# Hybrid attention, linear-recurrence and mixture-of-experts network forward pass

A Trainium2 kernel in raw Bass, and a series of changes to it. Each change is traced through the code, then its result is given.

The kernel keeps activations, constants and scratch in a few large SBUF buffers (`XS`, `HN`, `CAT`, `BIG`, `SM1`, `MISC`, `STAT`), and all matmul results go through eight PSUM banks cut from `PS`. Python code fills one instruction list per engine queue, and `together` interleaves generators at build time by the numbers that they yield. Each `do` adds one semaphore increment to its instruction and returns a token of semaphore and count, and later instructions wait on such tokens. `take`, `fr` and `free` hand out PSUM banks with the token of the last reader, while `load_chunk` streams weights into ring slots that matmuls release through `rel`. Attention layers run as two interleaved streams; a recurrent and gated-linear-attention layer, an expert layer and a final gated projection follow.

## The inputs

The reference program's inputs, by name, type and shape:

~~~text
x: float32 [1, 256, 1024]
c: float32 [1, 1024]
ctx: float32 [1, 256, 1024]
c_ctx: float32 [1024]
w_ada: float32 [2, 1024, 6144]
b_ada: float32 [2, 6144]
g_pre_mix: float32 [2, 1024]
w_in: float32 [2, 1024, 1536]
sink: float32 [2, 8]
w_sgu: float32 [2, 4, 128, 128]
b_sgu: float32 [2, 4, 128]
g_sgu: float32 [2, 4, 64]
g_mix: float32 [2, 1024]
w_out: float32 [2, 1024, 1024]
g_post_mix: float32 [2, 1024]
g_pre_ff: float32 [2, 1024]
w_ff1: float32 [2, 1024, 4096]
w_ff2: float32 [2, 4096, 1024]
g_post_ff: float32 [2, 1024]
p_2: float32 [1, 1, 256, 256]
w_in_2: float32 [1, 1024, 7184]
conv_w_2: float32 [1, 4, 1024]
conv_b_2: float32 [1, 1024]
lru_w_r_2: float32 [1, 8, 128, 128]
lru_b_r_2: float32 [1, 1024]
lru_w_i_2: float32 [1, 8, 128, 128]
lru_b_i_2: float32 [1, 1024]
lru_lambda_2: float32 [1, 1024]
gla_w_gate_2: float32 [1, 16, 512]
gla_b_gate_2: float32 [1, 512]
gla_norm_g_2: float32 [1, 256]
w_out_2: float32 [1, 1024, 1024]
ln1_g_2: float32 [1, 1024]
ln1_b_2: float32 [1, 1024]
w_router_2: float32 [1, 1024, 32]
b_router_2: float32 [1, 32]
w_up_2: float32 [1, 32, 1024, 2048]
b_up_2: float32 [1, 32, 2048]
w_down_2: float32 [1, 32, 1024, 1024]
b_down_2: float32 [1, 32, 1024]
ln2_g_2: float32 [1, 1024]
ln2_b_2: float32 [1, 1024]
w_ple_2: float32 [1, 256, 1024]
w_ple_gate_2: float32 [1, 1024, 1024]
b_ple_gate_2: float32 [1, 1024]
~~~

## The kernel

This version passes the check below. Parts that the changes do not touch are left out, as marked.

~~~python
import math
from contextlib import ExitStack
import numpy as np
import concourse.bass as bass
from concourse import mybir
from concourse.alu_op_type import AluOpType as ALU
F32 = mybir.dt.float32
ACT = mybir.ActivationFunctionType
AX = mybir.AxisListType
NEXP = 32
RING = 6
CW = 4096
def smalls(depth=2):
    one = [("cc", 16), ("ident", 128), ("ropec", 256), ("ropes", 256), ("rot", 128),
           ("bd", 256), ("dftc", 512), ("dfts", 512), ("band", 512)]
    for l in range(depth):
        one += [(f"b_ada{l}", 48), (f"g_pre_mix{l}", 8), (f"g_mix{l}", 8), (f"g_post_mix{l}", 8),
                (f"g_pre_ff{l}", 8), (f"g_post_ff{l}", 8), (f"sink{l}", 16), (f"b_sgu{l}", 256),
                (f"g_sgu{l}", 256), (f"w_sgu{l}", 512)]
    two = [("lev", 1024), ("conv_w", 32), ("conv_b", 8), ("lru_b_r", 8), ("lru_b_i", 8), ("lam", 8),
           ("gla_b", 4), ("gla_g", 2), ("ln1_g", 8), ("ln1_b", 8), ("ln2_g", 8), ("ln2_b", 8),
           ("b_ple", 8), ("b_router", 32), ("b_up", 512), ("w_router", 256), ("w_glr", 128),
# ... lines 23 to 32 left out
    def __init__(self, name, sem, depth=None):
        self.name = name
        self.sem, self.n, self.items, self.seen, self.depth = sem, 0, [], {}, depth
# ... lines 36 to 46 left out
    def do(self, fn, *toks):
        self.wait(*toks)
        if self.depth and self.n >= self.depth:
            self.wait((self.sem, self.n + 1 - self.depth))
        self.n += 1
        sem = self.sem
        self.items.append(lambda e: fn(e).then_inc(sem, 1))
        return (self.sem, self.n)
    def quiet(self, fn, *toks):
        self.wait(*toks)
        self.items.append(fn)
    def run(self, e):
        self.regs = [e.alloc_register(f"{self.name}_f{i}") for i in range(NEXP)]
        self.over = e.alloc_register(f"{self.name}_over")
        self.emit(e, self.items)
# ... lines 62 to 72 left out
    def __init__(self, sem):
        self.sem, self.n = sem, 0
def build(nc, A, out):
    (T1, W1), (T2, W2) = smalls()
    ctx = ExitStack()
    with ctx:
        def sb(name, w, p=128):
            return ctx.enter_context(nc.sbuf_tensor(name, [p, w], F32))
        def sem(name):
            return ctx.enter_context(nc.semaphore(name))
        SM1 = sb("SM1", max(W1, W2 + 0))
        XS_ = sb("XS", 4096)
        HN_ = sb("HN", 4096)
        CAT_ = sb("CAT", 4096)
        BIG = sb("BIG", 16384)
        RG = sb("RG", 3 * CW)
        STAT = sb("STAT", 512 * 3)
        MISC = sb("MISC", 1100)
        HOLD = sb("HOLD", 1024)
        SILK = SM1[:, W1:W1 + 256]
        MODT = sb("MODT", 96 * 2 + 16 * 6)
        BD = sb("BDN", 1024, 32)
        PS = ctx.enter_context(nc.psum_tensor("PS", [128, 4096], F32))
# ... lines 96 to 105 left out
        FLAG = ctx.enter_context(nc.sbuf_tensor("FLAG", [1, 40], mybir.dt.int32))
        s_out = sem("s_out")
        def view(t, off, *dims):
            w = int(np.prod(dims))
            a = t[:, off:off + w]
            if len(dims) == 2:
                a = a.rearrange("p (a b) -> p a b", a=dims[0])
            elif len(dims) == 3:
                a = a.rearrange("p (a b c) -> p a b c", a=dims[0], b=dims[1])
            return a
        def s1(n, *dims):
            o, w = T1[n]
            return view(SM1, o, *(dims or (w,)))
        def s2(n, *dims):
            o, w = T2[n]
            return view(SM1, o, *(dims or (w,)))
        def mm(bank_ap, pairs, *waits, start=True, stop=True, last=None, check=True):
            n = len(pairs)
            tok = None
            pe.wait(*waits)
            for i, (l, r) in enumerate(pairs):
                st, sp_ = start and i == 0, stop and i == n - 1
                def f(e, l=l, r=r, st=st, sp_=sp_):
                    return e.matmul(bank_ap, l, r, start=st, stop=sp_, skip_group_check=not check)
                if i < n - 1:
                    pe.quiet(f)
                elif last is not None:
                    last.n += 1
                    pe.quiet(lambda e, f=f: f(e).then_inc(last.sem, 1))
                    tok = (last.sem, last.n)
                else:
                    tok = pe.do(f)
            return tok
# ... lines 139 to 142 left out
        def take():
            while True:
                b = pool[turn[0] % len(pool)]
                turn[0] += 1
                if b not in opened or free[b] is not wait_of[b]:
                    opened.add(b)
                    wait_of[b] = free[b] = ("open", free[b])
                    return b
# ... lines 151 to 157 left out
        def fr(b):
            return free[b][1] if isinstance(free[b], tuple) and free[b][0] == "open" else free[b]
# ... lines 160 to 162 left out
        def ring(s):
            if s < 3:
                return RG[:, s * CW:(s + 1) * CW]
            return BIG[:, (s - 3) * CW:(s - 2) * CW]
        def load_chunk(src, wide=False, extra=(), at=None):
            s = min((x for x in range(RING if wide else 3) if x not in held), key=lambda x: slot_rel[x][0])
            n, tok = slot_rel[s]
            if n == 1 << 30:
                sp.wait(*extra)
            sp.wait(tok)
            slot_cnt[s] += 16
            sp.quiet(lambda e: e.dma_start(ring(s), src).then_inc(s_slot[s], 16))
            if at is None:
                held.add(s)
            else:
                slot_rel[s] = (at, (rel.sem, at))
            return s, (s_slot[s], slot_cnt[s])
        class Last:
            def __init__(self, tk):
                self.s = [x.name for x in s_slot].index(tk[0].name)
                self.sem = rel.sem
            @property
            def n(self):
                return rel.n
            @n.setter
            def n(self, v):
                rel.n = v
                held.discard(self.s)
                slot_rel[self.s] = (v, (rel.sem, v))
        sp.quiet(lambda e: e.dma_start(SM1[:, 0:144], A["sm1"][:, 0:144]).then_inc(s_cc, 16))
        act.quiet(lambda e: e.dma_start(XS_[:, :], A["xs"]).then_inc(s_in, 16))
        t_sm, t_in = (s_sm, 16), (s_in, 16)
        XS = XS_[:, :].rearrange("p (k t) -> p k t", k=8)
        HN = HN_[:, :].rearrange("p (k t) -> p k t", k=8)
        CAT = CAT_[:, :].rearrange("p (k t) -> p k t", k=8)
        ones = MISC[:, 0:128]
        epsb = MISC[:, 128:129]
        o512, o256 = MISC[:, 130:258], MISC[:, 258:386]
        onet = MISC[:, 386:642]
        MX, DN, ES, NM, RD = (MISC[:, 642 + 4 * i:646 + 4 * i] for i in range(5))
        SV = MISC[:, 662:1100]
        t_c = []
        t_c.append(dve.do(lambda e: e.memset(ones, 1.0 / 1024)))
        t_c.append(dve.do(lambda e: e.memset(o512, 1.0 / 512)))
        t_c.append(dve.do(lambda e: e.memset(o256, 1.0 / 256)))
        t_c.append(dve.do(lambda e: e.memset(onet, 1.0)))
        t_const = t_c[-1]
        SILP = HOLD[:, 0:256].rearrange("p (k s) -> p k s", s=32)
        ROW = view(SM1, W1 + 256, 2, 512)
        t = dve.do(lambda e: e.memset(HOLD[:, 0:256], 0.0))
        t_sil = act.do(lambda e: e.activation(SILP[:, :, 0:2], s1("cc", 8, 2), ACT.Silu), (s_cc, 16), t)
        t_sil = act.do(lambda e: e.activation(SILK, HOLD[:, 0:256], ACT.Copy), t_sil)
        row_free = [None, None]
        n_ada = [0]
        def mod(l):
            return MODT[:, 96 * l:96 * l + 96].rearrange("p (j s) -> p j s", s=2)
        def ada(l, c):
# ... lines 220 to 234 left out
            n_ada[0] += 1
            t = act.do(lambda e: e.activation(ROW[:, q, :], banks[b][:, :], ACT.Copy), (rel.sem, rel.n), row_free[q])
            free[b] = t
            yield 3
# ... lines 239 to 245 left out
            dst = mod(l)[:, 4 * c:4 * c + 4, :]
            bias = s1(f"b_ada{l}")[:, 4 * c:4 * c + 4].rearrange("p (j o) -> p j o", o=1).broadcast_to([128, 4, 2])
            part = banks[b2][:, :].rearrange("p (j g s) -> p j g s", j=4, g=4)
            sums = MODT[:, 192:200].rearrange("p (j s) -> p j s", s=2)
            dve.wait(t_sm)
            t = dve.do(lambda e: e.tensor_reduce(sums, part[:, :, :, 0:2].rearrange("p j g s -> p j s g"), AX.X, ALU.add), tok)
            free[b2] = t
            return dve.do(lambda e: e.tensor_tensor(dst, sums, bias, ALU.add), t)
        def coef(l, i):
            o = W1 + 1280 + 64 * l + 16 * i
            return SM1[:, o:o + 16].rearrange("p (k s) -> p k s", s=2)
        def gain(l, i, part, g, plus, tok):
            gv = s1(f"{g}{l}").rearrange("p (k o) -> p k o", o=1).broadcast_to([128, 8, 2])
            m = mod(l)[:, 8 * part:8 * part + 8, :]
            return dve.do(lambda e: e.scalar_tensor_tensor(coef(l, i), m, plus, gv, ALU.add, ALU.mult), tok)
        def rstd(bank, T, slot, tok, eps, s=0):
            r = STAT[:, 768 * s + 256 * slot:768 * s + 256 * slot + T]
            me = HOLD[:, 256 * s:256 * s + T]
            tm = HOLD[:, 512 + 256 * s:512 + 256 * s + T]
            ps = banks[bank][:, 0:T]
            a = dve.do(lambda e: e.tensor_scalar(me, ps, eps, None, ALU.add), tok)
            free[bank] = a
            b = act.do(lambda e: e.activation(r, me, ACT.Sqrt), a)
            yield 1
            c = dve.do(lambda e: e.reciprocal(r, r), b)
            d = dve.do(lambda e: e.tensor_tensor(tm, r, r, ALU.mult), c)
            d = dve.do(lambda e: e.scalar_tensor_tensor(tm, tm, -0.5, me, ALU.mult, ALU.mult), d)
            d = dve.do(lambda e: e.scalar_tensor_tensor(r, tm, 1.5, r, ALU.add, ALU.mult), d)
            return r, d
        def meansq(src, dst, ks, T, w, toks, dst_free=None):
# ... lines 276 to 280 left out
            for i, k in enumerate(ks):
                if i % 4 == 0:
                    yield 2
                tok = mm(banks[b][:, 0:T], [(w, dst[:, k, 0:T])], ts[i], fr(b), t_const,
                         start=i == 0, stop=i == len(ks) - 1)
            return b, tok
        class Mean:
            def __init__(self, src, dst, n, w):
                self.src, self.dst, self.n, self.w, self.i, self.due, self.b = src, dst, n, w, 0, None, None
# ... lines 290 to 293 left out
            def flush(self):
# ... lines 295 to 298 left out
                k, t = self.due
                self.tok = mm(banks[self.b][:, 0:256], [(self.w, self.dst[:, k, :])], t, fr(self.b), t_const,
                              start=self.i == 0, stop=self.i == self.n - 1)
                self.i += 1
                self.due = None
            def close(self):
                self.flush()
                return self.b, self.tok
        def finish(g):
            while True:
                try:
                    next(g)
                except StopIteration as e:
                    return e.value
        def own(t, s):
            return t[:, :, 256 * s:256 * s + 256]
        def prenorm(l, s, toks, ca, part_sh, tok_c, hn_free, eps=1e-6):
            X, N = own(XS, s), own(HN, s)
            b, tk = yield from meansq(X, N, range(8), 256, ones, toks, hn_free)
            r, tr = yield from rstd(b, 256, 0, tk, eps, s)
            m = mod(l)
            outt = []
            for k in range(8):
                a = dve.do(lambda e, k=k: e.scalar_tensor_tensor(
                    N[:, k, :], X[:, k, :], coef(l, ca)[:, k, s:s + 1], r, ALU.mult, ALU.mult), tr, tk, tok_c)
                outt.append(act.do(lambda e, k=k: e.activation(
                    N[:, k, :], N[:, k, :], ACT.Identity, bias=m[:, 8 * part_sh + k, s:s + 1]), a, tok_c))
            return outt
        def post(l, s, Y, mean, cg, tok_c):
            X = own(XS, s)
# ... lines 329 to 336 left out
        FFH = view(BIG, 0, 32, 256)
        Q = view(BIG, 8192, 4, 256)
        KZ = view(BIG, 9216, 2, 512)
        V = view(BIG, 10240, 4, 128)
        PT = view(BIG, 10752, 2, 2, 512)
        YM = view(BIG, 10752, 8, 256)
        U = view(BIG, 12800, 2, 256)
        GV = view(BIG, 13312, 2, 256)
        FT = view(BIG, 13824, 2, 256)
        GF = view(BIG, 14336, 2, 2, 256)
        P = view(BIG, 12800, 2, 2, 512)
        TMPA = view(BIG, 15360, 256)
        KR = view(BIG, 15616, 256)
        TMPB = view(BIG, 15872, 512)
        def linear(w, cols, src, T, toks, tk, emit, last_rel):
            for n, c in enumerate(cols):
                b = take()
                tok = mm(banks[b][:, 0:T], [(w[:, k, c:c + 128], src[:, k, 0:T]) for k in range(8)],
                         tk, toks, fr(b), last=Last(tk) if last_rel and n == len(cols) - 1 else None)
                free[b] = emit(n, banks[b][:, 0:T], tok)
# ... lines 357 to 361 left out
        def copy_to(dst, ps, tok, *w):
            return act.do(lambda e: e.activation(dst, ps, ACT.Copy), tok, *w)
        def wchunk(name, c, k=8):
            s, tk = load_chunk(A[name][c])
            return ring(s).rearrange("p (k n) -> p k n", k=k), tk
# ... lines 367 to 372 left out
        def keys_values(l, s, w, tk, hn, rel_last):
            N = own(HN, s)
# ... lines 375 to 404 left out
        done = set()
        def until(*what):
            while what not in done:
                yield 1
        def mix(l, s):
            while (l, 3) not in ada_t:
                yield 1
            N, C = own(HN, s), own(CAT, s)
# ... lines 413 to 463 left out
            t = dve.do(lambda e: e.tensor_scalar(SV[:, 16:24], SV[:, 0:8], 1.0 / 64, 1e-6, ALU.mult, ALU.add), t)
            t = act.do(lambda e: e.activation(SV[:, 32:40], SV[:, 16:24], ACT.Sqrt), t)
            t = dve.do(lambda e: e.reciprocal(SV[:, 48:56], SV[:, 32:40]), t)
            rb = SV[:, 48:56].rearrange("p (a o) -> p a o", o=1).broadcast_to([128, 8, 64])
# ... lines 468 to 476 left out
            for tt in range(2):
                b = take()
                for j in range(2):
                    tok = mm(banks[b][:, 256 * j:256 * j + 256], [(FT[:, j, tt * 128:tt * 128 + 128], bdm)], tf[j], fr(b))
                t = act.do(lambda e, tt=tt, b=b: e.activation(GF[:, tt].rearrange("p a b -> p (a b)"), banks[b][:, :], ACT.Copy), tok, mixed["p"])
                free[b] = t
                tg[tt] = t
            yield 2
            dc, ds = s1("dftc", 2, 256), s1("dfts", 2, 256)
            for j in range(2):
# ... lines 487 to 490 left out
                tok = mm(banks[b][:, 0:256], pairs, tg[0], tg[1], fr(b))
                t = act.do(lambda e, j=j, b=b: e.activation(C[:, 6 + j, :], banks[b][:, 0:256], ACT.Copy), tok)
                free[b] = t
                ct[6 + j] = t
                yield 2
            t_gf = tok
            for j in range(2):
                b = take()
                for tt in range(2):
                    for hf in range(2):
                        h = 2 * j + hf
                        tok = mm(banks[b][64 * hf:64 * hf + 64, tt * 128:tt * 128 + 128],
                                 [(GV[:, tt, h * 64:h * 64 + 64], wsT[:, h, :])], t_vh, fr(b))
                psv = banks[b][:, 0:256].rearrange("p (a t) -> p a t", t=128)
                bb = bsg[:, j:j + 1, :].broadcast_to([128, 2, 128])
                cv = C[:, 4 + j, :].rearrange("p (a t) -> p a t", t=128)
                t = dve.do(lambda e, psv=psv, bb=bb, cv=cv: e.tensor_tensor(cv, psv, bb, ALU.add), tok)
                free[b] = t
                ct[4 + j] = dve.do(lambda e, j=j: e.tensor_tensor(C[:, 4 + j, :], C[:, 4 + j, :], U[:, j, :], ALU.mult), t, tu[j])
                yield 1.5
            t_ugf = [t_gf, tok, ct[5]]
            if (l, s) == (0, 0):
                yield from until("mix", 0, 1)
            while s == 0 and (l, 1) not in kv:
                yield 1
            sinks = s1(f"sink{l}", 4, 4)
            band = s1("band", 2, 256)
            kvt = [kv[l, 1], kv[l, 0]] if s == 0 else [kv[l, 1]]
            wd = 512 if s == 0 else 256
            nk = wd // 128
            units = [(j, qb) for j in range(4) for qb in range(2)]
            ptr, pr_ = [None, None], [t_ugf, t_ugf]
            def scores(j, qb):
                bb = takes(2)
                for hf in range(2):
                    tok = mm(banks[bb[hf]][:, 0:wd],
                             [(Q[:, j, qb * 128:qb * 128 + 128], KZ[:, hf, 512 - wd:512])],
                             tq[j], kvt[0][0], kvt[-1][0], fr(bb[hf]))
                return bb, tok
            def small(i):
                par = i % 2
                return [x_[:, 2 * par:2 * par + 2] for x_ in (MX, DN, ES, NM, RD)]
            def soft_a(i, j, qb, bb, tok):
                par = i % 2
                mx, dn, es, nm, rd = small(i)
                both = PS[:, 512 * bb[0]:512 * bb[0] + 1024].rearrange("p (h c) -> p h c", h=2)
                if s == 0:
                    o = 128 - 128 * qb
                    mk = band[:, qb:qb + 1, o:o + 128].broadcast_to([128, 2, 128])
                    tok = dve.do(lambda e: e.tensor_tensor(both[:, :, o:o + 128], both[:, :, o:o + 128], mk, ALU.add), tok)
                t = dve.do(lambda e: e.tensor_reduce(mx, both[:, :, 0:wd], AX.X, ALU.max), tok)
                sk = sinks[:, j, 0:4:2]
                t = dve.do(lambda e: e.scalar_tensor_tensor(nm, mx, 0.125, sk, ALU.mult, ALU.max), t)
                tn = dve.do(lambda e: e.tensor_scalar(mx, nm, -1.0, None, ALU.mult), t)
                td = dve.do(lambda e: e.tensor_tensor(nm, sk, mx, ALU.add), tn)
                ex = []
                for hf in range(2):
                    t = act.do(lambda e, hf=hf: e.activation(P[:, par, hf, 0:wd], both[:, hf, 0:wd], ACT.Exp,
                                                            bias=mx[:, hf:hf + 1], scale=0.125,
                                                            accum_out=dn[:, hf:hf + 1]), tn, pr_[par])
                    free[bb[hf]] = t
                    ex.append(t)
                ex.append(act.do(lambda e: e.activation(es, nm, ACT.Exp), td))
                return ex
            def soft_b(i, ex):
                par = i % 2
                mx, dn, es, nm, rd = small(i)
                t = dve.do(lambda e: e.tensor_tensor(rd, dn, es, ALU.add), *ex)
                t = dve.do(lambda e: e.reciprocal(rd, rd), t)
                return [dve.do(lambda e, hf=hf: e.tensor_scalar(P[:, par, hf, 0:wd], P[:, par, hf, 0:wd], rd[:, hf:hf + 1], None, ALU.mult), t)
                        for hf in range(2)]
            def turned(i, pn):
                par = i % 2
                cp = []
                for hf in range(2):
                    b = take()
                    pe.wait(pn[hf], fr(b))
                    for kt in range(nk):
                        f = lambda e, b=b, kt=kt, hf=hf: e.transpose(banks[b][:, kt * 128:kt * 128 + 128],
                                                                    P[:, par, hf, kt * 128:kt * 128 + 128], s1("ident"))
                        tok = pe.do(f) if kt == nk - 1 else pe.quiet(f)
                    t = act.do(lambda e, b=b, hf=hf: e.activation(PT[:, par, hf, 0:wd], banks[b][:, 0:wd], ACT.Copy), tok, ptr[par], mixed["pt"])
                    free[b] = t
                    cp.append(t)
                pr_[par] = tok
                return cp
            def values(i, j, qb, cp):
                par = i % 2
                b = take()
                pe.wait(fr(b), *cp, *[x_[1] for x_ in kvt])
                for kt in range(nk):
                    for hf in range(2):
                        vt = kt if s == 0 else 2 + kt
                        f = lambda e, kt=kt, hf=hf, vt=vt: e.matmul(
                            banks[b][64 * hf:64 * hf + 64, 0:128], V[:, vt, 64 * hf:64 * hf + 64],
                            PT[:, par, hf, kt * 128:kt * 128 + 128], start=kt == 0, stop=kt == nk - 1)
                        tok = pe.do(f) if kt == nk - 1 and hf else pe.quiet(f)
                ptr[par] = tok
                t = act.do(lambda e: e.activation(C[:, j, qb * 128:qb * 128 + 128], banks[b][:, 0:128], ACT.Copy), tok)
                free[b] = t
                ct[j] = t
            n = len(units)
            exs, cps = {}, {}
            sc = {0: scores(*units[0])}
            yield 1.5
            for i in range(n + 2):
                if i + 1 < n:
                    sc[i + 1] = scores(*units[i + 1])
                if i < n:
                    exs[i] = soft_a(i, *units[i], *sc[i])
                if 0 <= i - 1 < n:
                    pn = soft_b(i - 1, exs[i - 1])
                yield 1.5
                if 0 <= i - 1 < n:
                    cps[i - 1] = turned(i - 1, pn)
                if 0 <= i - 2 < n:
                    values(i - 2, *units[i - 2], cps[i - 2])
                yield 4
            mixed["p"] = [pr_[0], pr_[1]]
            mixed["q"] = (pe.sem, pe.n)
            mixed["kv"] = (pe.sem, pe.n)
            done.add(("attention", l, s))
            yield 2
# ... lines 614 to 623 left out
            for c in range(2):
# ... lines 625 to 629 left out
                yield from linears(w, [0, 128, 256, 384], C, 256, mt, tk, e_y, True)
            mixed["cat"] = (rel.sem, rel.n)
            while (l, 11) not in ada_t:
                yield 1
# ... lines 634 to 636 left out
            xt[s], _ = yield from post(l, s, YM, mean, 1, gains[l, 3])
            mixed["pt"] = xt[s][-1]
            done.add(("mix", l, s))
            yield 10
        gains = {}
        ffh_free = [None]
        def ff(l, s):
            N, C = own(HN, s), own(CAT, s)
            hn = yield from prenorm(l, s, xt[s], 2, 3, gains[l, 3], None)
            yield 10
            if (l, s) == (0, 0):
                yield from until("ff2", 0, 1)
            h_t = []
            for c in range(8):
# ... lines 651 to 681 left out
        def adas(l, cs, dt=6):
            for c in cs:
                ada_t[l, c] = yield from ada(l, c)
                yield dt
        def chain(*gs):
            for g in gs:
                yield from g
        def together(*gs):
            clocks = [[0.0, i, g] for i, g in enumerate(gs)]
            while clocks:
                clocks.sort(key=lambda c: c[:2])
                try:
                    clocks[0][0] += next(clocks[0][2])
                except StopIteration:
                    clocks.pop(0)
        def after(g, wait):
            yield wait
            yield from g
# ... lines 700 to 719 left out
        T = 256
        XAP = view(BIG, 0, 8, 260)
        XA = view(BIG, 2080, 8, 256)
        R = view(BIG, 4128, 8, 256)
        S_ = view(BIG, 6176, 8, 256)
        I_ = view(BIG, 8224, 8, 256)
# ... lines 726 to 728 left out
        LG = view(BIG, 14368, 4, 256)
        GLR = view(BIG, 15392, 256)
        ET = HN_[:, 0:2048].rearrange("p (l t) -> p l t", l=8)
        KE = HN_[:, 2048:4096].rearrange("p (l t) -> p l t", l=8)
        QE = CAT_[:, 0:2048].rearrange("p (l t) -> p l t", l=8)
        YB = CAT_[:, 2048:4096].rearrange("p (k t) -> p k t", k=8)
        ACC = view(BIG, 0, 8, 256)
        H = XS[:, :, 0:256]
        SIDE = XS[:, :, 256:512]
        hsrc = x_toks
        def lin2(name, c, emit, T=256, src=XS, toks=None):
            s, tk = load_chunk(A[name][c])
            w = ring(s).rearrange("p (k n) -> p k n", k=8)
            linear(w, [0, 128, 256, 384], src, T, hsrc if toks is None else toks, tk, emit, True)
# ... lines 743 to 759 left out
        YA = S_
        def lin2g(name, c, emit):
            s, tk = load_chunk(A[name][c])
            w = ring(s).rearrange("p (k n) -> p k n", k=8)
            yield from linears(w, [0, 128, 256, 384], XS, 256, hsrc, tk, emit, True)
        def qkv():
            def e_q2(n, ps, tok):
                tq2[n] = act.do(lambda e: e.activation(Q2[:, n, :], ps, ACT.Copy, scale=128.0 ** -0.5), tok)
                return tq2[n]
            yield from lin2g("w_in_2", 4, e_q2)
            def e_k2(n, ps, tok):
                tk2[n] = act.do(lambda e: e.activation(K2[:, n, :], ps, ACT.Copy), tok)
                return tk2[n]
# ... lines 773 to 834 left out
        def log_gates():
            wgl = s2("w_glr", 8, 16)
            b = take()
            tok = mm(banks[b][0:16, 0:256], [(wgl[:, k, :], XS[:, k, 0:256]) for k in range(8)], fr(b), t_s2)
            t = copy_to(GLR[0:16, :], banks[b][0:16, 0:256], tok)
            free[b] = t
            wg = s2("w_gate", 4, 128)
            gb_ = s2("gla_b")
            yield 2
            G4 = ET.rearrange("p l t -> p (l t)")[:, 0:1024].rearrange("p (h t) -> p h t", h=4)
            A4 = ET.rearrange("p l t -> p (l t)")[:, 1024:2048].rearrange("p (h t) -> p h t", h=4)
            tab, tz_ = [], []
            tgl = t
# ... lines 848 to 853 left out
            t = act.do(lambda e: e.activation(A4, G4, ACT.Abs), *tz_)
            t = act.do(lambda e: e.activation(A4, A4, ACT.Exp, scale=-1.0), t)
            t = act.do(lambda e: e.activation(A4, A4, ACT.Ln, bias=1.0), t)
            t = dve.do(lambda e: e.scalar_tensor_tensor(G4, G4, 0.0, A4, ALU.min, ALU.subtract), t)
            t = dve.do(lambda e: e.tensor_scalar(G4, G4, 1.0 / 16, None, ALU.mult), t)
            for h in range(4):
                tlg.append(dve.do(lambda e, h=h: e.tensor_tensor_scan(LG[:, h, :], onet, G4[:, h, :], 0.0, ALU.mult, ALU.add), t))
        GA = SIDE
        def gate(c0_, fn, put):
            for c in range(2):
                def em(n, ps, tok, c=c):
                    return put(4 * c + n, ps, tok)
                yield from lin2g("w_in_2", c0_ + c, em)
        def put_ga(k, ps, tok):
            a = act.do(lambda e: e.activation(GA[:, k, :], ps, ACT.Gelu_apprx_tanh), tok)
            tya[k] = dve.do(lambda e: e.tensor_tensor(YA[:, k, :], YA[:, k, :], GA[:, k, :], ALU.mult), a, ya_t[k])
            return a
        def put_ma(k, ps, tok):
            a = act.do(lambda e: e.activation(XAP[:, k, 0:256], ps, ACT.Sigmoid), tok, ya_t[k])
            tya[k] = dve.do(lambda e: e.tensor_tensor(YA[:, k, :], YA[:, k, :], XAP[:, k, 0:256], ALU.mult), a, tya[k])
            return a
        GB = GA
        def put_go(k, ps, tok):
            tgo[k] = act.do(lambda e: e.activation(GB[:, k, :], ps, ACT.Silu), tok, tya[k])
            return tgo[k]
        def put_mb(k, ps, tok):
            a = act.do(lambda e: e.activation(XAP[:, k, 0:256], ps, ACT.Sigmoid), tok, tya[k])
            tgo[k] = dve.do(lambda e: e.tensor_tensor(GB[:, k, :], GB[:, k, :], XAP[:, k, 0:256], ALU.mult), a, tgo[k])
            return a
        def gla():
            lev = s2("lev", 8, 128)
            gg = s2("gla_g")
            STT = XA.rearrange("p k t -> p (k t)")
            SMK = R.rearrange("p k t -> p (k t)")
            ST = STT[:, 0:384]
            SQO = STT[:, 512:1024].rearrange("p (a t) -> p a t", a=2)
            OC = STT[:, 1024:1536].rearrange("p (a t) -> p a t", a=2)
            t_ke = t_et = None
            t_smr = None
            t_st = None
            for h in range(4):
                dts = []
                for l in range(8):
                    Bq = 1 << l
                    nb = 256 // (2 * Bq)
                    bv = LG[:, h, :].rearrange("p (n b) -> p n b", b=2 * Bq)
                    ref = bv[:, :, Bq - 1:Bq].broadcast_to([128, nb, 2 * Bq])
                    dv = ET[:, l, :].rearrange("p (n b) -> p n b", b=2 * Bq)
                    dts.append(dve.do(lambda e, dv=dv, bv=bv, ref=ref: e.tensor_tensor(dv, bv, ref, ALU.subtract), tlg, t_et))
                yield 3
                t = act.do(lambda e: e.activation(ET, ET, ACT.Abs), dts[-1])
                t = act.do(lambda e: e.activation(ET, ET, ACT.Exp, scale=-1.0), t)
                qb_ = Q2[:, h:h + 1, :].broadcast_to([128, 8, 256])
                kb_ = K2[:, h:h + 1, :].broadcast_to([128, 8, 256])
                tqe = dve.do(lambda e, qb_=qb_: e.tensor_tensor(QE, ET, qb_, ALU.mult), t, tq2[h], t_ke)
                tke = dve.do(lambda e, kb_=kb_: e.tensor_tensor(KE, ET, kb_, ALU.mult), t, tk2[h], t_ke)
                t_et = tke
                yield 9
                for tt in range(2):
                    sl = slice(tt * 128, tt * 128 + 128)
                    if tt:
                        yield 4
                    bs = [take(), take()]
                    toks = []
                    for l in range(8):
                        lh, rh = (KE[:, l, sl], QE[:, l, sl]) if l < 7 else (K2[:, h, sl], Q2[:, h, sl])
                        toks.append(mm(banks[bs[l // 4]][:, (l % 4) * 128:(l % 4) * 128 + 128], [(lh, rh)], tqe, tke, fr(bs[l // 4])))
                    for i in range(2):
                        t = dve.do(lambda e, i=i, bs=bs: e.tensor_tensor(SMK[:, 512 * i:512 * i + 512], banks[bs[i]][:, :],
                                                                 lev[:, 4 * i:4 * i + 4, :].rearrange("p a b -> p (a b)"), ALU.mult), toks[4 * i + 3], t_smr)
                        free[bs[i]] = t
                    t_smr = t = dve.do(lambda e, tt=tt: e.tensor_reduce(ST[:, tt * 128:tt * 128 + 128],
                                                        SMK[:, 0:1024].rearrange("p (l i) -> p i l", l=8), AX.X, ALU.add), t, t_st)
                    if tt == 0:
                        ts0 = t
                yield 3
                b = take()
                tok = mm(banks[b][:, 0:128], [(KE[:, 7, 0:128], QE[:, 7, 128:256])], fr(b))
                t_ke = tok
                ts2 = dve.do(lambda e, b=b: e.tensor_copy(ST[:, 256:384], banks[b][:, 0:128]), tok)
                free[b] = ts2
                yield 1
                b = take()
                for vt in range(2):
                    cs = slice(h * 256 + vt * 128, h * 256 + vt * 128 + 128)
                    mm(banks[b][:, vt * 256:vt * 256 + 128], [(V2[:, 0, cs], ST[:, 0:128])], ts2, t_smr, fr(b), tv2)
                    tok = mm(banks[b][:, vt * 256 + 128:vt * 256 + 256],
                             [(V2[:, 0, cs], ST[:, 256:384]), (V2[:, 1, cs], ST[:, 128:256])])
                t_st = tok
                ov = banks[b][:, :].rearrange("p (a t) -> p a t", a=2)
                tc = act.do(lambda e, ov=ov: e.activation(OC, ov, ACT.Copy), tok, yb_t[2 * h - 1] if h else None)
                free[b] = tc
                bq, tk_ = yield from meansq(OC, SQO, range(2), 256, o256, [tc, tc])
# ... lines 947 to 949 left out
                    t = dve.do(lambda e, vt=vt, k=k, r=r: e.scalar_tensor_tensor(YB[:, k, :], OC[:, vt, :], gg[:, vt:vt + 1], r, ALU.mult, ALU.mult), tr)
                    yb_t[k] = t
        together(chain(log_gates(), qkv()), lru())
        together(chain(gate(2, None, put_ga), gate(10, None, put_ma), gate(8, None, put_go), gate(12, None, put_mb)), gla())
        for k in range(8):
            yb_t[k] = dve.do(lambda e, k=k: e.tensor_tensor(YB[:, k, :], YB[:, k, :], GB[:, k, :], ALU.mult), yb_t[k], tgo[k])
        pT = s2("p", 2, 256)
        wp = s2("w_ple", 2, 1024)
        PW = own(HN, 1)
        for k in range(8):
            b = take()
            tok = mm(banks[b][:, 0:256], [(wp[:, i, k * 128:k * 128 + 128], pT[:, i, :]) for i in range(2)], fr(b))
            free[b] = act.do(lambda e, k=k, b=b: e.activation(PW[:, k, :], banks[b][:, 0:256], ACT.Copy), tok, (pe.sem, pe.n), (dve.sem, dve.n))
        ym_t = []
        for k in range(8):
            ym_t.append(dve.do(lambda e, k=k: e.tensor_tensor(YB[:, k, :], YB[:, k, :], YA[:, k, :], ALU.add), yb_t[k], tya[k]))
        AL = 2.0 ** 0.25
        H1 = HN[:, :, 0:256]
        H1f = HN
        def layernorm(Z, zt, dst, g_, b_, sq, extra):
            b = take()
            for k in range(8):
                tok = mm(banks[b][:, 0:256], [(ones, Z[:, k, 0:256])], zt[k], fr(b), start=k == 0, stop=k == 7)
            t = dve.do(lambda e, b=b: e.tensor_copy(HOLD[:, 0:256], banks[b][:, 0:256]), tok)
            free[b] = t
            zc = []
            for k in range(8):
                zc.append(dve.do(lambda e, k=k: e.tensor_tensor(Z[:, k, 0:256], Z[:, k, 0:256], HOLD[:, 0:256], ALU.subtract), t))
            b, tk_ = yield from meansq(Z, sq, range(8), 256, ones, zc, extra)
            r, tr = yield from rstd(b, 256, 0, tk_, 1e-5)
            o = []
            for k in range(8):
                a = dve.do(lambda e, k=k: e.scalar_tensor_tensor(Z[:, k, 0:256], Z[:, k, 0:256], s2(g_)[:, k:k + 1], r, ALU.mult, ALU.mult), tr)
                o.append(act.do(lambda e, k=k: e.activation(dst[:, k, 0:256], Z[:, k, 0:256], ACT.Identity, bias=s2(b_)[:, k:k + 1]), a, extra))
            return o
        ztk = []
        for c in range(2):
# ... lines 987 to 991 left out
            lin2("w_out_2", c, e_z, src=YB, toks=ym_t)
        h1 = finish(layernorm(XS, ztk, HN, "ln1_g", "ln1_b", SIDE, None))
        b = take()
        wro = s2("w_router", 8, 32)
        for tt in range(2):
            tok = mm(banks[b][:, tt * 32:tt * 32 + 32], [(HN[:, k, tt * 128:tt * 128 + 128], wro[:, k, :]) for k in range(8)], h1, fr(b))
        LGT = SV[:, 0:64].rearrange("p (a e) -> p a e", a=2)
        MSK = SV[:, 128:192].rearrange("p (a e) -> p a e", a=2)
        TM = SV[:, 192:256].rearrange("p (a e) -> p a e", a=2)
        GTE = SV[:, 256:320].rearrange("p (a e) -> p a e", a=2)
        EQ = SV[:, 320:384].rearrange("p (a e) -> p a e", a=2)
        M8 = SV[:, 384:400].rearrange("p (a e) -> p a e", a=2)
        c4b = SV[:, 400:408].rearrange("p (a e) -> p a e", a=2)
        brt = s2("b_router").rearrange("p (o e) -> p o e", o=1).broadcast_to([128, 2, 32])
        psl = banks[b][:, 0:64].rearrange("p (a e) -> p a e", a=2)
        t0 = dve.do(lambda e: e.tensor_tensor(LGT, psl, brt, ALU.add), tok)
        free[b] = t0
        GT = SV
        gtk = []
        for tt in range(2):
# ... lines 1012 to 1020 left out
            tn = dve.do(lambda e, tt=tt, v1=v1: e.tensor_scalar(c4b[:, tt, 2:3], v1, -1.0, None, ALU.mult), t)
            te = act.do(lambda e, tt=tt: e.activation(TM[:, tt, :], LGT[:, tt, :], ACT.Exp, bias=c4b[:, tt, 2:3]), tn)
            t = dve.do(lambda e, tt=tt: e.tensor_tensor(GTE[:, tt, :], TM[:, tt, :], MSK[:, tt, :], ALU.mult), te)
            t = dve.do(lambda e, tt=tt: e.tensor_reduce(c4b[:, tt, 3:4], GTE[:, tt, :], AX.X, ALU.add), t)
# ... lines 1025 to 1030 left out
        GTT = STAT[0:32, 1024:1280]
# ... lines 1032 to 1037 left out
        ACTT = CAT_[:, 0:2048].rearrange("p (k t) -> p k t", k=8)
        GBC = CAT_[:, 2048:2560].rearrange("p (a t) -> p a t", a=2)
        GH = CAT_[:, 2560:3072].rearrange("p (a t) -> p a t", a=2)
        SG = CAT_[:, 3072:3584].rearrange("p (a t) -> p a t", a=2)
        UH = CAT_[:, 3584:4096].rearrange("p (a t) -> p a t", a=2)
# ... lines 1043 to 1053 left out
        def accap(d):
            return banks[acc_b[d // 2]][:, (d % 2) * 256:(d % 2) * 256 + 256]
# ... lines 1056 to 1105 left out
        HTM = XS_[:, 0:2048].rearrange("p (a d) -> p a d", a=2)
        XG = [XS_[:, 2048 + 1024 * i:3072 + 1024 * i].rearrange("p (k s) -> p k s", k=8) for i in range(2)]
        AV = CAT_[:, 0:1024]
        AVT = CAT_[:, 1024:2048]
        YV = CAT_[:, 2048:3072]
        SEL = CAT_[:, 3072:3328].rearrange("p (a s) -> p a s", a=2)
        SELG = CAT_[:, 3328:3584].rearrange("p (a s) -> p a s", a=2)
        SCZ = CAT_[:, 3584:4096].rearrange("p (h t) -> p h t", h=2)
        SCF = view(BIG, 15872, 256)
        G1_, S1_, U1_ = (view(BIG, 14336 + 512 * i, 2, 256) for i in range(3))
        BUPR = view(BIG, 12288, 2048)
        LENS = NEXP
# ... lines 1118 to 1123 left out
        def gather(ex, ts, x_free):
            X = XG[ex % 2]
# ... lines 1126 to 1137 left out
        def expert(ex, wide, st):
            xg_t, sel_read, scat_read = st["xg"], st["sel_read"], st["scat"]
            X = XG[ex % 2]
            C = 128 if wide else 64
# ... lines 1142 to 1149 left out
            for c in range(4):
# ... lines 1151 to 1171 left out
                H_ = 2 if wide else 1
# ... lines 1173 to 1197 left out
            for half in range(2):
                b = take()
                pe.wait(av[2 * half + 1], fr(b))
                W_ = 512 if wide else 256
# ... lines 1202 to 1211 left out
            T_ = AVT[:, 0:8 * C].rearrange("p (k s) -> p k s", k=8)
            yt = []
            for c in range(2):
# ... lines 1215 to 1230 left out
                W_ = 512 if wide else 256
# ... lines 1232 to 1245 left out
        def snap():
            return [(q, q.n, dict(q.seen)) for q in queues], rel.n, list(free), turn[0]
# ... lines 1248 to 1270 left out
        POS = SV[:, 0:64].rearrange("p (a e) -> p a e", a=2)
        t = dve.do(lambda e: e.tensor_copy(SV[:, 0:64], banks[bq_][:, 0:64]), tok)
        CNT = SV[0:1, 408:440 - 2]
# ... lines 1274 to 1278 left out
        for tt in range(2):
            for half in range(2):
                b = take()
                pe.wait(h1, fr(b))
                for i in range(4):
                    k = 4 * half + i
                    f = lambda e, b=b, i=i, k=k, tt=tt: e.transpose(banks[b][:, i * 128:i * 128 + 128], HN[:, k, tt * 128:tt * 128 + 128], ID2)
                    tok = pe.do(f) if i == 3 else pe.quiet(f)
                t = act.do(lambda e, b=b, half=half, tt=tt: e.activation(HTM[:, tt, 512 * half:512 * half + 512], banks[b][:, :], ACT.Copy), tok)
                free[b] = t
                tks.append(t)
# ... lines 1290 to 1292 left out
            def ld(e, q=q):
                e.load(q.regs, FLAG[0:1, 0:32])
                return e.load(q.over, FLAG[0:1, 32:33])
# ... lines 1296 to 1336 left out
        for k in range(8):
            zt.append(dve.do(lambda e, k=k: e.scalar_tensor_tensor(XS[:, k, 0:256], HN[:, k, 0:256], AL, accap(k), ALU.mult, ALU.add), t_acc))
        for i in range(4):
            free[i] = zt[-1]
        pool[:] = list(range(8))
        h2 = finish(layernorm(XS, zt, HN, "ln2_g", "ln2_b", SIDE, zt[-1]))
        ZO = CAT_[:, 0:2048].rearrange("p (k t) -> p k t", k=8)
        OUTB = XS[:, :, 0:256]
        fin = []
        for c in range(2):
            s, tk = load_chunk(A["w_ple_gate"][c], True)
            w = ring(s).rearrange("p (k n) -> p k n", k=8)
            def e_p(n, ps, tok, c=c):
                k = 4 * c + n
                a = act.do(lambda e: e.activation(ZO[:, k, :], ps, ACT.Sigmoid, bias=s2("b_ple")[:, k:k + 1]), tok, t_acc)
                t = dve.do(lambda e: e.tensor_tensor(ZO[:, k, :], ZO[:, k, :], PW[:, k, :], ALU.mult), a)
                fin.append(dve.do(lambda e: e.tensor_tensor(ZO[:, k, :], ZO[:, k, :], HN[:, k, 0:256], ALU.add), t))
                return a
            linear(w, [0, 128, 256, 384], HN, 256, h2, tk, e_p, True)
            sp.wait(fin[-1])
            sp.quiet(lambda e, c=c: e.dma_start(out[:, 4 * c:4 * c + 4, :], ZO[:, 4 * c:4 * c + 4, :]).then_inc(s_out, 16))
        sp.wait((s_out, 32))
        block = ctx.enter_context(nc.Block())
        @block.sync
        def _(e):
            sp.emit(e, sp.items)
        @block.scalar
        def _(e):
            act.run(e)
        @block.vector
        def _(e):
            dve.run(e)
        @block.tensor
        def _(e):
            pe.run(e)
def constants():
# ... lines 1373 to 1379 left out
    c["ropec"] = np.tile(np.cos(ang).T, (2, 1))
    c["ropes"] = np.tile(np.sin(ang).T, (2, 1))
# ... lines 1382 to 1414 left out
def col(v):
    return v.reshape(-1, 128).T
def tiles8(w):
    n = w.shape[1] // 512
    return np.ascontiguousarray(w.reshape(8, 128, n, 512).transpose(2, 1, 0, 3)).reshape(n, 128, 4096)
def layout(inp):
# ... lines 1421 to 1427 left out
    A = {}
# ... lines 1429 to 1478 left out
def kernel(**inputs):
# ... lines 1480 to 1483 left out
    A = {n: nc.dram_tensor(f"in_{n}", a.shape, mybir.dt.from_np(a.dtype), kind="ExternalInput").ap() for n, a in arrays.items()}
    out = nc.dram_tensor("out_t", (128, 8, 256), F32, kind="ExternalOutput").ap()
# ... lines 1486 to 1490 left out
~~~

## The check

Each version is built for the chip and then run in the instruction-level simulator with its race detector on. The run must end, and the outputs must be finite and agree with the reference within bounds. A version can fail by a data race (a PSUM bank conflict among them), a semaphore race, a deadlock, NaN or inf, wrong values, a read of memory that it has not written, or a refusal by the build. The simulator fills memory that was never written with NaN and refuses most reads of bytes that still belong to an earlier tile.

## Change 1, to the kernel above

~~~diff
--- before.py
+++ after.py
@@ -196,7 +196,7 @@
         HN = HN_[:, :].rearrange("p (k t) -> p k t", k=8)
         CAT = CAT_[:, :].rearrange("p (k t) -> p k t", k=8)
         ones = MISC[:, 0:128]
-        epsb = MISC[:, 128:129]
+        epsb = {1e-6: MISC[:, 128:129], 1e-5: MISC[:, 129:130]}
         o512, o256 = MISC[:, 130:258], MISC[:, 258:386]
         onet = MISC[:, 386:642]
         MX, DN, ES, NM, RD = (MISC[:, 642 + 4 * i:646 + 4 * i] for i in range(5))
@@ -206,6 +206,8 @@
         t_c.append(dve.do(lambda e: e.memset(o512, 1.0 / 512)))
         t_c.append(dve.do(lambda e: e.memset(o256, 1.0 / 256)))
         t_c.append(dve.do(lambda e: e.memset(onet, 1.0)))
+        t_c.append(dve.do(lambda e: e.memset(MISC[:, 128:129], 1e-6)))
+        t_c.append(dve.do(lambda e: e.memset(MISC[:, 129:130], 1e-5)))
         t_const = t_c[-1]
         SILP = HOLD[:, 0:256].rearrange("p (k s) -> p k s", s=32)
         ROW = view(SM1, W1 + 256, 2, 512)
@@ -264,8 +266,8 @@
             tm = HOLD[:, 512 + 256 * s:512 + 256 * s + T]
             ps = banks[bank][:, 0:T]
             a = dve.do(lambda e: e.tensor_scalar(me, ps, eps, None, ALU.add), tok)
-            free[bank] = a
-            b = act.do(lambda e: e.activation(r, me, ACT.Sqrt), a)
+            b = act.do(lambda e: e.activation(r, ps, ACT.Sqrt, bias=epsb[eps]), tok, t_const)
+            free[bank] = [a, b]
             yield 1
             c = dve.do(lambda e: e.reciprocal(r, r), b)
             d = dve.do(lambda e: e.tensor_tensor(tm, r, r, ALU.mult), c)
@@ -891,7 +893,7 @@
             t_ke = t_et = None
             t_smr = None
             t_st = None
-            for h in range(4):
+            def decays(h):
                 dts = []
                 for l in range(8):
                     Bq = 1 << l
@@ -900,19 +902,22 @@
                     ref = bv[:, :, Bq - 1:Bq].broadcast_to([128, nb, 2 * Bq])
                     dv = ET[:, l, :].rearrange("p (n b) -> p n b", b=2 * Bq)
                     dts.append(dve.do(lambda e, dv=dv, bv=bv, ref=ref: e.tensor_tensor(dv, bv, ref, ALU.subtract), tlg, t_et))
-                yield 3
                 t = act.do(lambda e: e.activation(ET, ET, ACT.Abs), dts[-1])
-                t = act.do(lambda e: e.activation(ET, ET, ACT.Exp, scale=-1.0), t)
+                return act.do(lambda e: e.activation(ET, ET, ACT.Exp, scale=-1.0), t)
+            t_dec = decays(0)
+            yield 6
+            for h in range(4):
+                t = t_dec
                 qb_ = Q2[:, h:h + 1, :].broadcast_to([128, 8, 256])
                 kb_ = K2[:, h:h + 1, :].broadcast_to([128, 8, 256])
                 tqe = dve.do(lambda e, qb_=qb_: e.tensor_tensor(QE, ET, qb_, ALU.mult), t, tq2[h], t_ke)
                 tke = dve.do(lambda e, kb_=kb_: e.tensor_tensor(KE, ET, kb_, ALU.mult), t, tk2[h], t_ke)
                 t_et = tke
-                yield 9
+                yield 8
                 for tt in range(2):
                     sl = slice(tt * 128, tt * 128 + 128)
                     if tt:
-                        yield 4
+                        yield 5
                     bs = [take(), take()]
                     toks = []
                     for l in range(8):
@@ -926,13 +931,15 @@
                                                         SMK[:, 0:1024].rearrange("p (l i) -> p i l", l=8), AX.X, ALU.add), t, t_st)
                     if tt == 0:
                         ts0 = t
-                yield 3
+                yield 5
                 b = take()
                 tok = mm(banks[b][:, 0:128], [(KE[:, 7, 0:128], QE[:, 7, 128:256])], fr(b))
                 t_ke = tok
                 ts2 = dve.do(lambda e, b=b: e.tensor_copy(ST[:, 256:384], banks[b][:, 0:128]), tok)
                 free[b] = ts2
-                yield 1
+                if h < 3:
+                    t_dec = decays(h + 1)
+                yield 3
                 b = take()
                 for vt in range(2):
                     cs = slice(h * 256 + vt * 128, h * 256 + vt * 128 + 128)
~~~

The change makes `rstd` take its Sqrt directly from PSUM with a bias from `epsb`, and issues each head's `ET` decays one head ahead through `decays`. Two things are to be checked: whether the ACT and DVE reads of `banks[bank]` may coexist and both precede its reuse, and whether every earlier reader of `r` in `STAT` finishes before the Sqrt, no longer waiting on `a`, overwrites it.

`free[bank] = [a, b]` stores both tokens, and `mm` waits on `fr(b)` before it writes a bank, so the next matmul comes after both readers. Between the readers stands less. `a` is a DVE `tensor_scalar` of `ps` that waits for `tok`, the last mean-square matmul. `b` is an ACT Sqrt of the same `ps`, 256 fp32 columns on 128 partitions, and it waits for `tok, t_const`. `t_const` is a memset token from the start of the program. One PE increment therefore releases both, and no wait of `b` names `a`.

The Trainium skill, page "PSUM — Partial Sum Buffer", states that two engines may not access one bank in the same 32-partition quadrant at once, reads against reads included, and that the hardware does not arbitrate. Here all four quadrants are shared.

For `r`, the Sqrt has lost its wait on `a`, which stood behind DVE's earlier readers. The first call of `rstd` has no earlier `r`, yet its two reads of the bank are already unordered. That pair on `PS` is the race.

Verdict: it fails with a data race.

Result: the version failed with a data race.

~~~text
PsumBankConflict: PSUM bank conflict (core 0): Activation READ(PS) and the earlier DVE READ(PS) both use PSUM bank 0, partitions 0-31, and nothing orders them: the earlier instruction is DVE instruction #21 and engine Activation is only synchronized with DVE instructions through #10. Two engines may not access one 2048-byte PSUM bank within the same 32-partition quadrant at the same time, reads included and whether or not their bytes overlap (here partitions 0-127 on DVE and 0-127 on Activation): the bank is one single-ported RAM per partition and the hardware does not arbitrate. On trn2 the NEFF runs to completion and NRT reports TRAINIUM_NC_ERROR_TYPE_PSUM_COLLISION (NRT_EXEC_COMPLETED_WITH_ERR, code 1004), a colliding read can return corrupted data and a colliding Activation or DVE write is mostly dropped; measured for every pairing of a PE write, an Activation read or write and a DVE read or write in one block, clean across quadrants and across banks. Order the two with a semaphore wait, or put them on different banks. (neuron-cc's scheduler fences such pairs, in a pass concourse does not run; Tile serializes the accesses to each PSUM bank.)
[cut]
~~~

## Change 2, to the kernel above

~~~diff
--- before.py
+++ after.py
@@ -196,7 +196,7 @@
         HN = HN_[:, :].rearrange("p (k t) -> p k t", k=8)
         CAT = CAT_[:, :].rearrange("p (k t) -> p k t", k=8)
         ones = MISC[:, 0:128]
-        epsb = MISC[:, 128:129]
+        epsb = {1e-6: MISC[:, 128:129], 1e-5: MISC[:, 129:130]}
         o512, o256 = MISC[:, 130:258], MISC[:, 258:386]
         onet = MISC[:, 386:642]
         MX, DN, ES, NM, RD = (MISC[:, 642 + 4 * i:646 + 4 * i] for i in range(5))
@@ -206,6 +206,8 @@
         t_c.append(dve.do(lambda e: e.memset(o512, 1.0 / 512)))
         t_c.append(dve.do(lambda e: e.memset(o256, 1.0 / 256)))
         t_c.append(dve.do(lambda e: e.memset(onet, 1.0)))
+        t_c.append(dve.do(lambda e: e.memset(MISC[:, 128:129], 1e-6)))
+        t_c.append(dve.do(lambda e: e.memset(MISC[:, 129:130], 1e-5)))
         t_const = t_c[-1]
         SILP = HOLD[:, 0:256].rearrange("p (k s) -> p k s", s=32)
         ROW = view(SM1, W1 + 256, 2, 512)
@@ -891,7 +893,7 @@
             t_ke = t_et = None
             t_smr = None
             t_st = None
-            for h in range(4):
+            def decays(h):
                 dts = []
                 for l in range(8):
                     Bq = 1 << l
@@ -900,19 +902,22 @@
                     ref = bv[:, :, Bq - 1:Bq].broadcast_to([128, nb, 2 * Bq])
                     dv = ET[:, l, :].rearrange("p (n b) -> p n b", b=2 * Bq)
                     dts.append(dve.do(lambda e, dv=dv, bv=bv, ref=ref: e.tensor_tensor(dv, bv, ref, ALU.subtract), tlg, t_et))
-                yield 3
                 t = act.do(lambda e: e.activation(ET, ET, ACT.Abs), dts[-1])
-                t = act.do(lambda e: e.activation(ET, ET, ACT.Exp, scale=-1.0), t)
+                return act.do(lambda e: e.activation(ET, ET, ACT.Exp, scale=-1.0), t)
+            t_dec = decays(0)
+            yield 6
+            for h in range(4):
+                t = t_dec
                 qb_ = Q2[:, h:h + 1, :].broadcast_to([128, 8, 256])
                 kb_ = K2[:, h:h + 1, :].broadcast_to([128, 8, 256])
                 tqe = dve.do(lambda e, qb_=qb_: e.tensor_tensor(QE, ET, qb_, ALU.mult), t, tq2[h], t_ke)
                 tke = dve.do(lambda e, kb_=kb_: e.tensor_tensor(KE, ET, kb_, ALU.mult), t, tk2[h], t_ke)
                 t_et = tke
-                yield 9
+                yield 8
                 for tt in range(2):
                     sl = slice(tt * 128, tt * 128 + 128)
                     if tt:
-                        yield 4
+                        yield 5
                     bs = [take(), take()]
                     toks = []
                     for l in range(8):
@@ -926,13 +931,15 @@
                                                         SMK[:, 0:1024].rearrange("p (l i) -> p i l", l=8), AX.X, ALU.add), t, t_st)
                     if tt == 0:
                         ts0 = t
-                yield 3
+                yield 5
                 b = take()
                 tok = mm(banks[b][:, 0:128], [(KE[:, 7, 0:128], QE[:, 7, 128:256])], fr(b))
                 t_ke = tok
                 ts2 = dve.do(lambda e, b=b: e.tensor_copy(ST[:, 256:384], banks[b][:, 0:128]), tok)
                 free[b] = ts2
-                yield 1
+                if h < 3:
+                    t_dec = decays(h + 1)
+                yield 3
                 b = take()
                 for vt in range(2):
                     cs = slice(h * 256 + vt * 128, h * 256 + vt * 128 + 128)
~~~

The change fills two `epsb` columns of `MISC` with constants, issues each head's `ET` decays one head ahead through `decays`, and adjusts the yields in `gla`. Two things are to be checked: whether the `t_et` that `decays` sees orders its writes to `ET` after the current head's `QE` and `KE` products, and whether the `MISC` columns written are disjoint from `ones` and `o512`.

`decays` is nested in `gla` and only reads `t_et`, so each call sees the value bound at that moment. `decays(h + 1)` runs after `t_et = tke`, and all eight subtracts into `ET` wait for it. `tqe` is issued directly before `tke` and increments the same semaphore; the Trainium skill, page "PSUM — Partial Sum Buffer", calls the VectorE queue strict FIFO. The count of `tke` therefore covers both products that read `ET`. The score matmuls that follow read `KE`, `QE`, `K2` and `Q2`.

Forward, Abs waits for `dts[-1]`, Exp waits for Abs, and the next `tqe` and `tke` wait for that Exp through `t = t_dec`. They also wait for `t_ke`, the matmul on `KE[:, 7, 0:128]`, before they overwrite `QE` and `KE`.

In `MISC`, `ones` is 0:128, the new columns are 128:129 and 129:130, and `o512` starts at 130. The three ranges do not meet. `t_const` becomes the sixth memset's token, a higher count on the same semaphore, so its waiters still follow all four older constants.

Verdict: it passes the check.

Result: the version passed the check.

## Change 3, on top of change 2

~~~diff
--- before.py
+++ after.py
@@ -206,8 +206,6 @@
         t_c.append(dve.do(lambda e: e.memset(o512, 1.0 / 512)))
         t_c.append(dve.do(lambda e: e.memset(o256, 1.0 / 256)))
         t_c.append(dve.do(lambda e: e.memset(onet, 1.0)))
-        t_c.append(dve.do(lambda e: e.memset(MISC[:, 128:129], 1e-6)))
-        t_c.append(dve.do(lambda e: e.memset(MISC[:, 129:130], 1e-5)))
         t_const = t_c[-1]
         SILP = HOLD[:, 0:256].rearrange("p (k s) -> p k s", s=32)
         ROW = view(SM1, W1 + 256, 2, 512)
@@ -266,8 +264,8 @@
             tm = HOLD[:, 512 + 256 * s:512 + 256 * s + T]
             ps = banks[bank][:, 0:T]
             a = dve.do(lambda e: e.tensor_scalar(me, ps, eps, None, ALU.add), tok)
-            free[bank] = a
-            b = act.do(lambda e: e.activation(r, me, ACT.Sqrt), a)
+            b = act.do(lambda e: e.activation(r, ps, ACT.Sqrt, bias=epsb[eps]), tok, t_const)
+            free[bank] = [a, b]
             yield 1
             c = dve.do(lambda e: e.reciprocal(r, r), b)
             d = dve.do(lambda e: e.tensor_tensor(tm, r, r, ALU.mult), c)
~~~

The change removes the two memsets of the `epsb` columns and makes `rstd` compute its Sqrt from the PSUM bank with `epsb[eps]` as bias. Two things are to be checked: whether each reader of `banks[bank]` and of the old `r` is ordered now that the Sqrt does not wait on `a`, and whether `MISC[:, 128:130]` is written before the Sqrt reads it.

In `rstd`, `a` is a DVE `tensor_scalar` that reads `ps` after `tok`. The Sqrt `b` now reads `ps` as well, on ACT, after `tok, t_const`. In the version it starts from, `b` read `me` and waited for `a`; here no wait connects the two. `free[bank] = [a, b]` protects only the next writer. Both reads cover 256 columns on all 128 partitions of one bank. The Trainium skill, page "PSUM — Partial Sum Buffer", forbids two engines on one bank and quadrant at once, two reads included. The old `r` has also lost its order through `a`, but the first call has no old `r`, and its bank reads already race.

`t_const` now closes four memsets: columns 0:128, 130:258, 258:386 and 386:642. Columns 128 and 129 are in none of them, so the Sqrt's bias comes from bytes that nothing it waits for has filled. That is a second fault, but the bank pair is already unordered when the Sqrt makes its read.

Verdict: it fails with a data race.

Result: the version failed with a data race.

~~~text
PsumBankConflict: PSUM bank conflict (core 0): Activation READ(PS) and the earlier DVE READ(PS) both use PSUM bank 0, partitions 0-31, and nothing orders them: the earlier instruction is DVE instruction #19 and engine Activation is only synchronized with DVE instructions through #8. Two engines may not access one 2048-byte PSUM bank within the same 32-partition quadrant at the same time, reads included and whether or not their bytes overlap (here partitions 0-127 on DVE and 0-127 on Activation): the bank is one single-ported RAM per partition and the hardware does not arbitrate. On trn2 the NEFF runs to completion and NRT reports TRAINIUM_NC_ERROR_TYPE_PSUM_COLLISION (NRT_EXEC_COMPLETED_WITH_ERR, code 1004), a colliding read can return corrupted data and a colliding Activation or DVE write is mostly dropped; measured for every pairing of a PE write, an Activation read or write and a DVE read or write in one block, clean across quadrants and across banks. Order the two with a semaphore wait, or put them on different banks. (neuron-cc's scheduler fences such pairs, in a pass concourse does not run; Tile serializes the accesses to each PSUM bank.)
[cut]
~~~

## Change 4, to the kernel above

~~~diff
--- before.py
+++ after.py
@@ -953,13 +953,6 @@
         together(chain(gate(2, None, put_ga), gate(10, None, put_ma), gate(8, None, put_go), gate(12, None, put_mb)), gla())
         for k in range(8):
             yb_t[k] = dve.do(lambda e, k=k: e.tensor_tensor(YB[:, k, :], YB[:, k, :], GB[:, k, :], ALU.mult), yb_t[k], tgo[k])
-        pT = s2("p", 2, 256)
-        wp = s2("w_ple", 2, 1024)
-        PW = own(HN, 1)
-        for k in range(8):
-            b = take()
-            tok = mm(banks[b][:, 0:256], [(wp[:, i, k * 128:k * 128 + 128], pT[:, i, :]) for i in range(2)], fr(b))
-            free[b] = act.do(lambda e, k=k, b=b: e.activation(PW[:, k, :], banks[b][:, 0:256], ACT.Copy), tok, (pe.sem, pe.n), (dve.sem, dve.n))
         ym_t = []
         for k in range(8):
             ym_t.append(dve.do(lambda e, k=k: e.tensor_tensor(YB[:, k, :], YB[:, k, :], YA[:, k, :], ALU.add), yb_t[k], tya[k]))
@@ -1342,6 +1335,8 @@
         h2 = finish(layernorm(XS, zt, HN, "ln2_g", "ln2_b", SIDE, zt[-1]))
         ZO = CAT_[:, 0:2048].rearrange("p (k t) -> p k t", k=8)
         OUTB = XS[:, :, 0:256]
+        pT = s2("p", 2, 256)
+        wp = s2("w_ple", 2, 1024)
         fin = []
         for c in range(2):
             s, tk = load_chunk(A["w_ple_gate"][c], True)
@@ -1349,7 +1344,10 @@
             def e_p(n, ps, tok, c=c):
                 k = 4 * c + n
                 a = act.do(lambda e: e.activation(ZO[:, k, :], ps, ACT.Sigmoid, bias=s2("b_ple")[:, k:k + 1]), tok, t_acc)
-                t = dve.do(lambda e: e.tensor_tensor(ZO[:, k, :], ZO[:, k, :], PW[:, k, :], ALU.mult), a)
+                b = take()
+                tok2 = mm(banks[b][:, 0:256], [(wp[:, i, k * 128:k * 128 + 128], pT[:, i, :]) for i in range(2)], fr(b))
+                t = dve.do(lambda e: e.tensor_tensor(ZO[:, k, :], ZO[:, k, :], banks[b][:, 0:256], ALU.mult), a, tok2)
+                free[b] = t
                 fin.append(dve.do(lambda e: e.tensor_tensor(ZO[:, k, :], ZO[:, k, :], HN[:, k, 0:256], ALU.add), t))
                 return a
             linear(w, [0, 128, 256, 384], HN, 256, h2, tk, e_p, True)
~~~

The change drops the early `PW` product and computes it inside `e_p`, where DVE multiplies `ZO` by the PSUM result. Two things are to be checked: whether `p` and `w_ple` in `SM1` still hold their loaded values when the final matmuls read them, and whether all later accesses stay ordered without the ACT waits on `(pe.sem, pe.n)` and `(dve.sem, dve.n)`.

`p` and `w_ple` are entries of table two in `SM1`. The removed matmuls waited only for `fr(b)`; the new ones stand later in the same PE queue, behind every load wait PE had made. The printed views of the expert stage lie elsewhere: `HTM` and `XG` in `XS_`, `AV`, `AVT`, `YV`, `SEL` and `SCZ` in `CAT_`, `BUPR`, `SCF` and `G1_` in `BIG`, the router's in `MISC` and `STAT`. Table two stays live: `s2("ln2_g")` and `s2("b_ple")` are read from it after that stage.

The `w_out_2` matmuls wait for `ym_t`, DVE tokens issued after every `YB` product. In the first `layernorm`, the ACT writes into `HN`, over `ET` and `KE`, wait for `a`; `a` waits for `tr`, which rests on mean-square matmuls issued after all of `gla`'s. Matmuls complete in program order, and the DVE reads of `ET` stand before `a` in its FIFO queue, so the old readers are done. The squares that go into `SIDE`, over `GB`, are given the `zc` tokens, which DVE issues after its last read of `GB`.

Inside `e_p`, `linear`'s bank is still marked open, so `take()` returns a different one. PE waits for `fr(b)`, DVE for `a, tok2`, and `free[b] = t` guards the next writer.

Verdict: it passes the check.

Result: the version passed the check.

## Change 5, to the kernel above

~~~diff
--- before.py
+++ after.py
@@ -891,7 +891,7 @@
             t_ke = t_et = None
             t_smr = None
             t_st = None
-            for h in range(4):
+            def decays(h):
                 dts = []
                 for l in range(8):
                     Bq = 1 << l
@@ -900,9 +900,12 @@
                     ref = bv[:, :, Bq - 1:Bq].broadcast_to([128, nb, 2 * Bq])
                     dv = ET[:, l, :].rearrange("p (n b) -> p n b", b=2 * Bq)
                     dts.append(dve.do(lambda e, dv=dv, bv=bv, ref=ref: e.tensor_tensor(dv, bv, ref, ALU.subtract), tlg, t_et))
-                yield 3
                 t = act.do(lambda e: e.activation(ET, ET, ACT.Abs), dts[-1])
-                t = act.do(lambda e: e.activation(ET, ET, ACT.Exp, scale=-1.0), t)
+                return act.do(lambda e: e.activation(ET, ET, ACT.Exp, scale=-1.0), t)
+            t_dec = decays(0)
+            yield 6
+            for h in range(4):
+                t = t_dec
                 qb_ = Q2[:, h:h + 1, :].broadcast_to([128, 8, 256])
                 kb_ = K2[:, h:h + 1, :].broadcast_to([128, 8, 256])
                 tqe = dve.do(lambda e, qb_=qb_: e.tensor_tensor(QE, ET, qb_, ALU.mult), t, tq2[h], t_ke)
@@ -932,7 +935,9 @@
                 t_ke = tok
                 ts2 = dve.do(lambda e, b=b: e.tensor_copy(ST[:, 256:384], banks[b][:, 0:128]), tok)
                 free[b] = ts2
-                yield 1
+                if h < 3:
+                    t_dec = decays(h + 1)
+                yield 3
                 b = take()
                 for vt in range(2):
                     cs = slice(h * 256 + vt * 128, h * 256 + vt * 128 + 128)
~~~

The change moves the `ET` decay computation into `decays`, called once before the head loop and then for head `h + 1` while head `h` is being finished. Two things are to be checked: whether `t_et`, as read inside `decays`, holds back the new `ET` writes until `QE` and `KE` have been formed, and whether `tlg` orders the first call after the last use of `G4` in `ET`.

`t_et` is a local of `gla` that `decays` reads and never assigns, so the value at call time counts. In head `h`, `t_et = tke` comes straight after the two products, and `decays(h + 1)` is called only after `ts2`. Its eight subtracts carry `tlg, t_et`. `tke` is the DVE count one above `tqe`, with one increment per instruction in a FIFO queue, so both reads of `ET` are finished before the first subtract writes. The `t` inside `decays` is its own local; the next head takes `t = t_dec`, the Exp token, and both products wait for it.

For the first call `t_et` is `None`, and `tlg` is what orders it. `G4` is `ET` columns 0:1024 and `A4` is 1024:2048. `A4` is read by the `scalar_tensor_tensor` into `G4`; the scaling waits for that, and the four scans that read `G4` wait for the scaling. Each scan appends its token to `tlg`. The `together` call with `log_gates()` returns before the one with `gla()` starts, so all four tokens are present and the first writes follow every scan.

Verdict: it passes the check.

Result: the version passed the check.
